# A change to a kernel

A Trainium2 kernel in Tile. Each change is traced through the code before it is run; then its result is given, and at the end why.

## The inputs

From the reference program:

~~~python
D_MODEL = 1024
BATCH = 1
SEQ = 2048
DEPTH = 2
CTX_LEN = 256
GRID_W = 64
HG_HEADS = 4
HG_DK = 64
HG_DV = 64
HG_W = HG_HEADS * HG_DV
MLA_HEADS = 4
MLA_NOPE = 128
MLA_ROPE = 64
MLA_DV = 128
MLA_Q_RANK = 256
MLA_KV_RANK = 128
MLA_QK = MLA_NOPE + MLA_ROPE
MLA_W = MLA_HEADS * MLA_DV
MLA_SCALE = MLA_QK ** -0.5
GLA_HEADS = 4
GLA_DK = 32
GLA_DV = 64
GLA_GATE_RANK = 16
GLA_TAU = 16.0
GLA_W = GLA_HEADS * GLA_DV
MIX_W = HG_W + MLA_W + GLA_W
CHUNK = 64
Q_BLOCK = 128
ROPE_BASE = 10000.0
ROPE_FREQS = MLA_ROPE // 4
NORM_EPS = 1e-6
FORGET_MIN = 1e-6
DEEPNORM_ALPHA = (2 * DEPTH) ** 0.25
DEEPNORM_BETA = (8 * DEPTH) ** -0.25
IN_SPLITS = (HG_HEADS * HG_DK, HG_HEADS * HG_DK, HG_HEADS * HG_DK, HG_W, HG_W,
             MLA_Q_RANK, MLA_KV_RANK, MLA_ROPE, MLA_W,
             GLA_HEADS * GLA_DK, GLA_HEADS * GLA_DK, GLA_W, GLA_GATE_RANK, GLA_GATE_RANK, GLA_W)
IN_W = sum(IN_SPLITS)
kernel_name = "hymba_hgrn2_mla_gla_prefix_trunk"
F32 = jnp.float32
def setup_inputs(seed: int = 0) -> dict:
    key = jax.random.key(seed)
    ks = jax.random.split(key, 19)
    def nrm(k, shape, s):
        return jax.random.normal(k, shape, F32) * s
    D = D_MODEL
    return {
        "x": nrm(ks[0], (BATCH, SEQ, D), 1.0),
        "c": nrm(ks[1], (BATCH, D), 1.0),
        "ctx": nrm(ks[2], (BATCH, CTX_LEN, D), 1.0),
        "c_ctx": nrm(ks[3], (D,), 1.0),
        "w_mod": nrm(ks[4], (DEPTH, D, 3 * D), 0.5 * D ** -0.5),
        "b_mod": nrm(ks[5], (DEPTH, 3 * D), 0.02),
        "w_in": nrm(ks[6], (DEPTH, D, IN_W), D ** -0.5),
        "w_out": nrm(ks[7], (DEPTH, MIX_W, D), DEEPNORM_BETA * MIX_W ** -0.5),
        "ln_g": 1.0 + nrm(ks[8], (DEPTH, D), 0.02),
        "ln_b": nrm(ks[9], (DEPTH, D), 0.02),
        "hg_lb_logits": nrm(ks[10], (DEPTH, 2, HG_HEADS * HG_DK), 0.5),
        "hg_norm_g": 1.0 + nrm(ks[11], (DEPTH, HG_DV), 0.02),
        "mla_q_norm_g": 1.0 + nrm(ks[12], (DEPTH, MLA_Q_RANK), 0.02),
        "mla_kv_norm_g": 1.0 + nrm(ks[13], (DEPTH, MLA_KV_RANK), 0.02),
        "mla_w_uq": nrm(ks[14], (DEPTH, MLA_Q_RANK, MLA_HEADS * MLA_QK), MLA_Q_RANK ** -0.5),
        "mla_w_ukv": nrm(ks[15], (DEPTH, MLA_KV_RANK, MLA_HEADS * (MLA_NOPE + MLA_DV)),
                          MLA_KV_RANK ** -0.5),
        "gla_w_a2": nrm(ks[16], (DEPTH, 2, GLA_GATE_RANK, GLA_HEADS * GLA_DK),
                         GLA_GATE_RANK ** -0.5),
        "gla_b_a": nrm(ks[17], (DEPTH, 2, GLA_HEADS * GLA_DK), 0.1),
        "gla_norm_g": 1.0 + nrm(ks[18], (DEPTH, GLA_DV), 0.02),
    }
def setup_inputs(seed=0):
    import zlib
    import numpy as np
    out = dict(_drawn_inputs(seed))
    spreads = {}
    factors = {'ctx': 8.0,
     'c_ctx': 8.0,
     'b_mod': 8.0,
     'hg_lb_logits': 8.0,
     'hg_norm_g': 8.0,
     'mla_q_norm_g': 8.0,
     'mla_kv_norm_g': 8.0,
     'mla_w_uq': 8.0,
     'mla_w_ukv': 3.131,
     'gla_w_a2': 6.224,
     'gla_b_a': 8.0,
     'gla_norm_g': 8.0}
    for name, (base, spread) in spreads.items():
        noise = np.random.default_rng([zlib.crc32(name.encode()), seed]).standard_normal(out[name].shape)
        drawn = base * np.exp(spread * noise) if base else spread * noise
        out[name] = __import__('jax').numpy.asarray(drawn.astype(out[name].dtype))
    for name, factor in factors.items():
        out[name] = (out[name] * factor).astype(out[name].dtype)
    return out
~~~

## The kernel

This version passes the check below. Parts that the changes do not touch are left out, as marked.

~~~python
from contextlib import ExitStack
import concourse.bass as bass
import concourse.tile as tile
from concourse import mybir
from concourse.masks import make_identity
F32 = mybir.dt.float32
F32R = mybir.dt.float32r
U8 = mybir.dt.uint8
AF = mybir.ActivationFunctionType
ALU = mybir.AluOpType
AX = mybir.AxisListType
PSUM = bass.MemoryType.PSUM
DRAM = bass.MemoryType.DRAM
P = 128
D = 1024
KD = D // P
CTX = 256
NCT = CTX // P
DEPTH = 2
TCOLS = 1024
NCOLS = 2016
ALPHA = float((2 * DEPTH) ** 0.25)
SCALE = float(192.0 ** -0.5)
EPS = 1e-6
FMIN = 1e-6
SEG = 128
def view(ap, offset, dims, parts=None):
    pd = list(ap.ap[0])
    if parts is not None:
        pd[1] = parts
    return bass.AP(ap.tensor, ap.offset + offset, [pd] + [list(d) for d in dims])
class Trunk:
    def __init__(self, ctx, tc, io, nlat):
        self.tc = tc
        self.nc = tc.nc
        self.io = io
        self.nlat = nlat
# ... lines 38 to 45 stand in the diff
            nc.scalar.copy(hi, src)
        else:
            nc.vector.tensor_copy(hi, src)
        if lo_eng == "pool":
            nc.gpsimd.tensor_tensor(lo, src, hi, op=ALU.subtract)
        else:
            nc.vector.tensor_tensor(lo, src, hi, op=ALU.subtract)
    def rsqrt(self, pool, v, n, name):
        r = pool.tile([P, n], F32, tag=name, name=name)
        self.nc.gpsimd.tensor_tensor(r, v, self.mhalf[:, :n], op=ALU.pow)
        return r
    def constants(self):
        nc, io, c = self.nc, self.io, self.cpool
        self.ident = c.tile([P, P], F32, name="ident")
        make_identity(nc, self.ident)
# ... lines 61 to 63 left out
        with self.tc.tile_pool(name="cm", bufs=1) as cm:
            mf = cm.tile([P, 6, 64], F32, name="mf")
            nc.sync.dma_start(out=mf, in_=io["lmask"])
            nc.vector.tensor_copy(self.mask, mf)
    def layer_params(self, l):
        nc, io, tc = self.nc, self.io, self.tc
        S = {}
        c = self.cpool
        S["mod"] = self.dpool.tile([2, 3 * D], F32, name=f"mod{l}")
        S["scT"] = c.tile([P, KD, 2], F32, tag="scT", bufs=2, name=f"scT{l}")
        S["shT"] = c.tile([P, KD, 2], F32, tag="shT", bufs=2, name=f"shT{l}")
        with tc.tile_pool(name=f"mp{l}", bufs=1, reuse_waits="tile") as mp, \
                tc.tile_pool(name=f"mps{l}", bufs=1, reuse_waits="tile", space=PSUM) as ps:
            cs = mp.tile([P, KD, 2], F32, name="cs")
            nc.sync.dma_start(out=cs[:, :, 0], in_=io["c"][0].rearrange("(k p) -> p k", p=P))
            nc.sync.dma_start(out=cs[:, :, 1], in_=io["c_ctx"].rearrange("(k p) -> p k", p=P))
            sg = mp.tile([P, KD, 2], F32, name="sg")
            nc.scalar.activation(sg, cs, AF.Sigmoid)
            sc = mp.tile([P, KD, 2], F32, name="sc")
            nc.vector.tensor_mul(sc, sg, cs)
            bm = mp.tile([2, 3 * D], F32, name="bm")
            nc.scalar.dma_start(out=bm, in_=io["b_mod"][l:l + 1, :].to_broadcast([2, 3 * D]))
            row = mp.tile([2, 3 * D], F32, name="row")
            wm = io["w_mod"][l].rearrange("(k p) n -> p k n", p=P)
            for nb in range(6):
                pm = ps.tile([2, 512], F32, tag="pm", bufs=2, name="pm")
                for kk in range(4):
                    w = mp.tile([P, 2, 512], F32, tag="w", bufs=6, name="w")
                    eng = nc.sync if kk % 2 else nc.scalar
# ... lines 93 to 98 left out
            pt = ps.tile([P, 2 * KD, 2], F32, name="pt")
            for j in range(2 * KD):
                nc.tensor.transpose(pt[:, j, :], row[:, j * P:(j + 1) * P], self.ident[0:2, 0:2])
            nc.vector.tensor_copy(S["shT"], pt[:, 0:KD, :])
            nc.vector.tensor_scalar(S["scT"], pt[:, KD:2 * KD, :], 1.0, None, op0=ALU.add)
            nc.sync.dma_start(out=S["mod"], in_=row)
            if l > 0:
# ... lines 106 to 118 left out
                lb = c.tile([P, 4], F32, tag="lb", name=f"lb{l}")
# ... lines 120 to 122 left out
                oml = c.tile([P, 4], F32, tag="oml", name=f"oml{l}")
# ... lines 124 to 128 left out
            nc.scalar.dma_start(out=uk, in_=io["ukT"][l].rearrange("h d r -> d h r"))
            ur = mp.tile([P, 2, 256], F32, name="ur")
            nc.scalar.dma_start(out=ur, in_=io["uqr"][l].rearrange("(b p) n -> p b n", p=P))
            S["mh"] = c.tile([P, 2, 4, P], F32R, tag="mh", name=f"mh{l}")
            S["ml"] = c.tile([P, 2, 4, P], F32R, tag="ml", name=f"ml{l}")
            for b in range(2):
                pw = ps.tile([P, 4, P], F32, tag="pm", bufs=2, name="pw")
# ... lines 136 to 138 left out
                self.split(S["mh"][:, b], S["ml"][:, b], pw)
            S["urh"] = c.tile([P, 2, 256], F32R, tag="urh", name=f"urh{l}")
            S["url"] = c.tile([P, 2, 256], F32R, tag="url", name=f"url{l}")
            self.split(S["urh"], S["url"], ur)
            S["uv"] = c.tile([P, 4, P], F32, tag="uv", name=f"uv{l}")
            nc.sync.dma_start(out=S["uv"], in_=io["uv"][l].rearrange("r (h d) -> r h d", h=4))
            S["wa2"] = c.tile([32, 2, P], F32, tag="wa2", name=f"wa2{l}")
            nc.vector.memset(S["wa2"], 0.0)
            for d in range(2):
                nc.sync.dma_start(out=S["wa2"][16 * d:16 * d + 16, d, :], in_=io["w_a2"][l, d])
            S["ba"] = c.tile([P, 2], F32, tag="ba", name=f"ba{l}")
            nc.sync.dma_start(out=S["ba"], in_=io["ba_cols"][l])
        d = self.dpool
        nt = self.nt
        S["F"] = d.tile([P, 2, 3, nt], F32, name=f"dF{l}")
        S["K"] = d.tile([P, 2, 2, nt], F32, name=f"dK{l}")
        S["GK"] = d.tile([P, nt], F32, name=f"dGK{l}")
        S["Q"] = d.tile([P, 3, nt], F32, name=f"dQ{l}")
        S["nat"] = d.tile([nt, 1536], F32, name=f"dnat{l}")
        S["cqT"] = d.tile([P, 2, nt], F32, name=f"dcq{l}")
        S["kT"] = d.tile([P, 2, nt], F32, name=f"dkT{l}")
        S["kN"] = d.tile([P, self.ntiles, P], F32, name=f"dkN{l}")
        S["sb"] = d.tile([P, self.ntiles, 2, 3, 64], F32, name=f"dsb{l}")
        S["y"] = d.tile([nt, D], F32, name=f"dy{l}")
        return S
    def xrows(self, l, t):
        if l > 0:
            return self.xs[t * P:(t + 1) * P, :]
        if t < NCT:
# ... lines 168 to 381 stand in the diff
            return slice(s * P + 64 * e, s * P + 64 * e + 64), slice(64 * e, 64 * e + 64), s, h
        r = 64 * e + 32 * (s - 2)
        return slice(2 * P + r, 2 * P + r + 32), slice(r, r + 32), 2, h
    def chunk_products(self, rp, rps, kT, vt, name):
        nc = self.nc
        pk = rps.tile([P, 3, P], F32, tag="mi", name="pk")
        for b in range(3):
            nc.tensor.transpose(pk[:, b, :], kT[:, b, :], self.ident)
        kn = rp.tile([P, 3 * P], F32, tag="kn", bufs=2, name="kn")
        nc.scalar.copy(kn, pk.rearrange("p b n -> p (b n)"))
        pu = rps.tile([P, 2, 512], F32, tag="R", name=name)
        for h in (0, 1, 4, 5, 2, 3, 6, 7):
            ksl, rows, blk, vb = self.head_rows(h)
            for c in range(2):
                cs = slice(64 * c, 64 * c + 64)
                nc.tensor.matmul(pu[rows, c, blk * 64:blk * 64 + 64], kn[cs, ksl],
                                 vt[cs, vb * 64:vb * 64 + 64], start=True, stop=True,
                                 tile_position=(64 * c, rows.start))
        return pu
    def back_states(self, S, rp, rps):
        nc = self.nc
        st = rp.tile([P, 3, 64], F32, tag="sf", bufs=4, name="stb")
        nc.vector.memset(st, 0.0)
        for t in list(range(NCT))[::-1] + list(range(NCT, self.ntiles))[::-1]:
            tk = slice(t * P, (t + 1) * P)
            f = rp.tile([P, 1 + 3 * SEG], F32, tag="fa", bufs=2, name="bf")
            nc.gpsimd.memset(f[:, 0:1], 0.0)
            nc.sync.dma_start(out=f[:, 1:].rearrange("p (b n) -> p b n", b=3), in_=S["F"][:, 1, :, tk])
            k = rp.tile([P, 3, SEG], F32, tag="ka", bufs=2, name="bk")
            nc.scalar.dma_start(out=k[:, 0:2, :], in_=S["K"][:, 1, :, tk])
            nc.scalar.dma_start(out=k[:, 2, :], in_=S["GK"][:, tk])
            vt = rp.tile([P, 512], F32, tag="vg", bufs=2, name="bv")
            nc.sync.dma_start(out=vt, in_=S["nat"][tk, 0:512])
            pe = rp.tile([P, 3 * SEG], F32, tag="qa", name="bpe")
            nc.vector.tensor_tensor_scan(pe, f[:, 0:3 * SEG], self.reset, 0.0, op0=ALU.mult, op1=ALU.max)
            tt = rp.tile([P, 3, SEG // 64], F32, tag="btt", bufs=2, name="btt")
            last = [[SEG, 3], [64, SEG // 64]]
            nc.vector.tensor_tensor(tt, view(pe[:], 63, last), view(f[:], 64, last), op=ALU.mult)
            kf = k.rearrange("p b n -> p (b n)")
            nc.vector.tensor_tensor(kf, kf, pe, op=ALU.mult)
            pu = self.chunk_products(rp, rps, k, vt, "pub")
            for c in (1, 0):
                nc.scalar.dma_start(out=S["sb"][:, t, c], in_=st)
                nst = rp.tile([P, 3, 64], F32, tag="sf", bufs=4, name="stb")
                for b in range(3):
                    nc.vector.scalar_tensor_tensor(
                        out=nst[:, b, :], in0=st[:, b, :], scalar=tt[:, b, c:c + 1],
                        in1=pu[:, c, b * 64:b * 64 + 64], op0=ALU.mult, op1=ALU.add)
                st = nst
            yield
    def recur(self, l, S, rp, rps):
        nc = self.nc
        L3 = 3 * SEG
        L4 = 4 * SEG
        st = rp.tile([P, 3, 64], F32, tag="sf", bufs=4, name="stf")
        nc.vector.memset(st, 0.0)
        for t in range(self.ntiles):
            tk = slice(t * P, (t + 1) * P)
            need = l < DEPTH - 1 or t >= NCT
            fa = rp.tile([P, 2, 3, SEG], F32, tag="fa", bufs=2, name="fa")
            nc.sync.dma_start(out=fa, in_=S["F"][:, :, :, tk])
            ka = rp.tile([P, 2, 3, SEG], F32, tag="ka", bufs=2, name="ka")
            for d in range(2):
# ... lines 445 to 451 stand in the diff
                for e in range(2):
                    for i in range(2):
                        r = 64 * e + 32 * i
                        nc.sync.dma_start(out=qs[r:r + 32, 2 + i, :], in_=S["Q"][r:r + 32, 2, tk])
                sbt = rp.tile([P, 2, 3, 64], F32, tag="sbt", bufs=2, name="sbt")
                nc.scalar.dma_start(out=sbt, in_=S["sb"][:, t])
                qa = rp.tile([P, 2, 4, SEG], F32, tag="qa", name="qa")
                for d in range(2):
                    nc.vector.tensor_tensor(qa[:, 1 - d, 0:3, :], qs[:, 0:3, :], fa[:, d], op=ALU.mult)
                    nc.vector.tensor_tensor(qa[:, 1 - d, 3, :], qs[:, 3, :], fa[:, d, 2, :], op=ALU.mult)
                ksum = rp.tile([P, 3, SEG], F32, tag="km", bufs=2, name="ksum")
                nc.vector.tensor_tensor(ksum, ka[:, 0], ka[:, 1], op=ALU.add)
                acc = rp.tile([P, 2, 256], F32, tag="acc", bufs=2, name="acc")
            ta = fa
            for lv in range(-1, 6):
                c = 1 if lv < 0 else 1 << lv
                if need:
                    if lv < 0:
                        km = ksum
                    else:
                        km = rp.tile([P, 3, SEG], F32, tag="km", bufs=2, name="km")
                        nc.scalar.copy(km.rearrange("p b (a d c) -> p (b a) d c", d=2, c=c),
# ... lines 474 to 479 left out
                kap, tap = ka[:], ta[:]
                if lv < 5 and need:
                    kv = view(kap, 0, [[2 * c, nb], [L3 + c, 2], [1, c]])
                    nc.vector.tensor_tensor(kv, kv, view(tap, 1, [[2, nb], [lt - 1, 2], [0, c]]), op=ALU.mult)
                else:
                    kv = view(kap, 0, [[2 * c, nb], [1, c]])
                    nc.vector.tensor_tensor(kv, kv, view(tap, 1, [[2, nb], [0, c]]), op=ALU.mult)
                if need:
                    qap = qa[:]
                    nq = SEG // (2 * c)
                    for d in range(2):
                        q0 = d * (L4 + c)
                        tb = lt + 1 if d == 0 else 0
# ... lines 493 to 499 left out
                ta = tn
            pu = self.chunk_products(rp, rps, ka[:, 0], vt, "puf")
            sts = []
            for c in range(2):
# ... lines 504 to 509 left out
                st = nst
# ... lines 511 to 513 left out
    def level_scores(self, rps, km, q, c, lv, acc):
        nc = self.nc
        pa = rps.tile([P, 2, 512], F32, tag="R", name="pa")
        for sl in range(4):
            for ch in range(2):
                tk = ch * 64
# ... lines 520 to 535 left out
    def chunk_outputs(self, S, rp, rps, t, acc, qa, vt, sbt, sts):
# ... lines 537 to 540 left out
        po = rps.tile([P, 2, 512], F32, tag="R", name="po")
# ... lines 542 to 560 left out
        ss = rp.tile([P, 8], F32, tag="rss", bufs=2, name="rss")
        nc.vector.tensor_reduce(ss, sq.rearrange("p (h d) -> p h d", d=64), axis=AX.X, op=ALU.add)
        nc.vector.tensor_scalar(ss, ss, 1.0 / 64, EPS, op0=ALU.mult, op1=ALU.add)
        r = self.rsqrt(rp, ss, 8, "rrs")
        o3 = o.rearrange("p (h d) -> p h d", d=64)
        nc.vector.tensor_tensor(o3, o3, r.unsqueeze(2).to_broadcast([P, 8, 64]), op=ALU.mult)
        nc.vector.tensor_mul(o, o, vt[:, 512:1024])
        nc.sync.dma_start(out=S["y"][t * P:(t + 1) * P, 0:512], in_=o)
    def query_group(self, S, ap, aps, t):
# ... lines 570 to 572 left out
        nc.sync.dma_start(out=cq, in_=S["cqT"][:, :, t * P:t * P + 256])
        ch = ap.tile([P, 2, 256], F32R, tag="cqh", name="cqh")
        cl = ap.tile([P, 2, 256], F32R, tag="cql", name="cql")
        self.split(ch, cl, cq)
        G["qh"], G["ql"] = [], []
        for hp in range(2):
# ... lines 579 to 587 left out
                        n += 1
            self.split(qh, ql, pq)
            G["qh"].append(qh)
            G["ql"].append(ql)
        G["rh"], G["rl"] = [], []
        for j in range(2):
            pr = aps.tile([P, 256], F32, tag="mi", name="pr")
            tk = slice(j * P, (j + 1) * P)
            n = 0
            for b in range(2):
                for c, w in ((ch, S["urh"]), (ch, S["url"]), (cl, S["urh"])):
                    nc.tensor.matmul(pr, c[:, b, tk], w[:, b, :], start=(n == 0), stop=(n == 5))
                    n += 1
# ... lines 601 to 607 stand in the diff
            pt = aps.tile([P, 4, P], F32, tag="mi", name="ptq")
            for h in range(4):
                nc.tensor.transpose(pt[:, h, :], qn[:, h].rearrange("p i f -> p (i f)"), self.ident)
            rh = ap.tile([P, 4, P], F32R, tag="rh", bufs=3, name="rh")
            rl = ap.tile([P, 4, P], F32R, tag="rl", bufs=3, name="rl")
            self.split(rh, rl, pt)
            G["rh"].append(rh)
            G["rl"].append(rl)
        return G
    def attend(self, S, K, ap, aps, G, t, j):
        nc = self.nc
        nk = CTX if t < NCT else self.nt
        nch = nk // P
        tk = slice(j * P, (j + 1) * P)
        mg = ap.tile([P, 512], F32, tag="mg", bufs=2, name="mg")
        nc.sync.dma_start(out=mg, in_=S["nat"][t * P:(t + 1) * P, 1024:1536])
        ym = ap.tile([P, 512], F32, tag="ym", bufs=2, name="ym")
        for hp in range(2):
            pexp, rinv = [], []
            for i in range(2):
                h = 2 * hp + i
                sx = ap.tile([P, self.nt], F32, tag="sx", bufs=3, name="sx")
                mx = ap.tile([P, 8], F32, tag="mx", bufs=2, name="mx")
                nb = 0
                for s in range(0, nk, 512):
                    n = min(512, nk - s)
                    pss = aps.tile([P, 512], F32, tag="s", bufs=2, name="pss")
                    ks = slice(s, s + n)
                    nc.tensor.matmul(pss[:, :n], G["qh"][hp][:, i, tk], K["cth"][:, ks], start=True, stop=False)
                    nc.tensor.matmul(pss[:, :n], G["qh"][hp][:, i, tk], K["ctl"][:, ks], start=False, stop=False)
                    nc.tensor.matmul(pss[:, :n], G["ql"][hp][:, i, tk], K["cth"][:, ks], start=False, stop=False)
                    nc.tensor.matmul(pss[:, :n], G["rh"][j][:, h, :], K["ks"][:, ks], start=False, stop=False)
                    nc.tensor.matmul(pss[:, :n], G["rl"][j][:, h, :], K["ks"][:, ks], start=False, stop=True)
                    nc.vector.tensor_scalar(sx[:, ks], pss[:, :n], SCALE, None, op0=ALU.mult, op1=ALU.max,
                                            accum_out=mx[:, nb:nb + 1])
                    nb += 1
                nm = ap.tile([P, 1], F32, tag="nm", bufs=2, name="nm")
                if nb > 1:
                    nc.vector.tensor_reduce(nm, mx[:, :nb], axis=AX.X, op=ALU.max)
# ... lines 647 to 656 left out
            def weigh(kc, ph, pl):
                for c in range(2):
                    ks = slice((kc + c) * P, (kc + c + 1) * P)
                    nc.tensor.matmul(oc, K["cnh"][:, ks], ph[:, c, :], start=(kc + c == 0), stop=False)
                    nc.tensor.matmul(oc, K["cnl"][:, ks], ph[:, c, :], start=False, stop=False)
                for c in range(2):
                    ks = slice((kc + c) * P, (kc + c + 1) * P)
                    nc.tensor.matmul(oc, K["cnh"][:, ks], pl[:, c, :], start=False, stop=(kc + c == nch - 1))
            held = None
            for kc in range(0, nch, 2):
                pt = aps.tile([P, 2, 2, P], F32, tag="pt", bufs=2, name="ptp")
# ... lines 668 to 689 left out
    def mix(self, l, S):
        nc, tc = self.nc, self.tc
        with tc.tile_pool(name=f"ap{l}", bufs=1, reuse_waits="tile") as ap, tc.tile_pool(name=f"rp{l}", bufs=1, reuse_waits="tile") as rp, \
                tc.tile_pool(name=f"aps{l}", bufs=1, reuse_waits="tile", space=PSUM) as ps:
# ... lines 694 to 703 left out
                nc.vector.tensor_tensor(K["ks"][64:128, ks], raw[1][64:128, ks], K["ks"][64:128, ks],
                                        op=ALU.subtract)
# ... lines 706 to 742 left out
    def output(self, l, S):
        nc, io, tc = self.nc, self.io, self.tc
        last = l == DEPTH - 1
        with tc.tile_pool(name=f"op{l}", bufs=1, reuse_waits="tile") as op, \
                tc.tile_pool(name=f"ops{l}", bufs=1, reuse_waits="tile", space=PSUM) as ps:
# ... lines 748 to 761 left out
            for t in range(NCT if last else 0, self.ntiles):
                who = 1 if t < NCT else 0
# ... lines 764 to 766 left out
                xt = op.tile([P, D], F32, tag="xt", bufs=2, name="xto")
# ... lines 768 to 770 left out
                for q in range(2):
                    pt = ps.tile([P, 4, P], F32, tag="tr", bufs=3, name="pty")
# ... lines 773 to 777 left out
                for n in range(2):
                    cs = slice(n * 512, (n + 1) * 512)
                    pz = ps.tile([P, 512], F32, tag="pz", bufs=4, name="pzo")
# ... lines 781 to 786 left out
                st = op.tile([P, 2, 6], F32, tag="sto", bufs=2, name="sto")
                for i in range(2):
                    nc.vector.bn_stats(st[:, i, :], z[:, i * 512:(i + 1) * 512])
                mv = op.tile([P, 2], F32, tag="mvo", bufs=2, name="mvo")
                nc.vector.bn_aggr(mv, st)
                ve = op.tile([P, 1], F32, tag="veo", bufs=2, name="veo")
                nc.vector.tensor_scalar(ve, mv[:, 1:2], EPS, None, op0=ALU.add)
                rs = self.rsqrt(op, ve, 1, "rso")
                nc.vector.scalar_tensor_tensor(out=z, in0=z, scalar=mv[:, 0:1], in1=lng,
                                               op0=ALU.subtract, op1=ALU.mult)
                nc.vector.scalar_tensor_tensor(out=z, in0=z, scalar=rs, in1=lnb, op0=ALU.mult, op1=ALU.add)
                if last:
                    nc.sync.dma_start(out=io["out"][0][(t - NCT) * P:(t - NCT + 1) * P, :], in_=z)
                else:
                    nc.sync.dma_start(out=self.xs_next[rows, :], in_=z)
    def run(self):
        tc = self.tc
        self.xs = None
        for l in range(DEPTH):
# ... lines 806 to 808 left out
            if l < DEPTH - 1:
                self.xs_next = self.dpool.tile([self.nt, D], F32, name=f"xs{l}")
            self.output(l, S)
            if l < DEPTH - 1:
                self.xs = self.xs_next
def host_arrays(i):
    import numpy as np
    g = {k: np.asarray(v) for k, v in i.items()}
    depth = g["w_in"].shape[0]
    nlat = g["x"].shape[1]
    cuts = np.cumsum([0, 256, 256, 256, 256, 256, 256, 128, 64, 512, 128, 128, 256, 16, 16, 256])
    names = ["hq", "hff", "hfb", "hi", "hgate", "mcq", "mckv", "mkr", "mgate", "gq", "gk", "gv", "gaf", "gab", "ggate"]
    col = {n: np.arange(cuts[j], cuts[j + 1]) for j, n in enumerate(names)}
    def heads(a, b):
        r = []
        for e in range(2):
            for s in range(4):
                h, src = (2 * s + e, a) if s < 2 else (2 * e + s - 2, b)
                r.append(src[64 * h:64 * h + 64])
        return np.concatenate(r)
# ... lines 829 to 835 stand in the diff
    hg, gl = g["hg_norm_g"], g["gla_norm_g"]
    lb = g["hg_lb_logits"].reshape(depth, 2, 2, 128)
    f = np.float32
    pos_r = np.repeat(np.arange(nlat // 64, dtype=f), 64)
    pos_c = np.tile(np.arange(64, dtype=f), nlat // 64)
    inv = f(1.0) / (f(10000.0) ** (np.arange(16, dtype=f) / f(16)))
    ang = (np.stack([pos_r, pos_c], -1)[:, :, None] * inv).astype(np.float64)
    cs, sn = np.cos(ang).astype(f), np.sin(ang).astype(f)
    j = np.arange(64)
    masks = []
    for lv in range(6):
        c = 1 << lv
        same = (j[:, None] // (2 * c)) == (j[None, :] // (2 * c))
        masks.append(same & ((j[:, None] // c) != (j[None, :] // c)))
    mask = np.stack(masks, 1).astype(np.float32)
    arrays = {
        "x": g["x"], "c": g["c"], "ctx": g["ctx"], "c_ctx": g["c_ctx"], "w_mod": g["w_mod"], "b_mod": g["b_mod"],
        "w_in": g["w_in"][:, :, order], "w_out": g["w_out"][:, yorder, :], "ln_g": g["ln_g"], "ln_b": g["ln_b"],
        "lb_cols": lb.transpose(3, 0, 1, 2).reshape(128, depth, 4),
        "gcat": np.concatenate([hg, hg, gl, gl, hg, hg, gl, gl], 1),
        "gq": g["mla_q_norm_g"], "gkv": g["mla_kv_norm_g"],
# ... lines 857 to 859 left out
        "rope": np.stack([np.stack([cs, cs], 2).reshape(nlat, 64), np.stack([-sn, sn], 2).reshape(nlat, 64)], 1),
# ... lines 861 to 863 left out
def build(nc, arrays, nlat):
    io = {}
    for name, a in arrays.items():
        io[name] = nc.dram_tensor(f"in_{name}_dram", a.shape, mybir.dt.from_np(a.dtype), kind="ExternalInput").ap()
    io["out"] = nc.dram_tensor("out_0_dram", (1, nlat, D), F32, kind="ExternalOutput").ap()
    with tile.TileContext(nc) as tc, ExitStack() as ctx:
        Trunk(ctx, tc, io, nlat).run()
# ... lines 871 to 878 left out
~~~

## The check

Each version is built for the chip and then run in the instruction-level simulator with its race detector on. The run must end, and the outputs must be finite and agree with the reference within bounds. A version can fail by a data race, a semaphore race, a deadlock, NaN or inf, wrong values, a read of memory that it has not written, or a refusal by the build. The simulator fills memory that was never written with NaN and refuses most reads of bytes that still belong to an earlier tile. Tile gives a tile its slot at its first write; tiles of one tag take their slots in the order in which the code first writes them, while other ready work may be reordered; a deadlock over slots is found when the kernel is built. The race detector takes semaphore waits and drains, with what follows from them, as order. Queue order serves between TensorE's matmuls and transposes, except in the row-tile case below; on another engine it does not order a compute instruction's write after an earlier compute instruction's read, whatever the distance. It also counts as data races, when nothing orders them, two engines on one PSUM bank and 32-partition quadrant, reads included; two matmuls from different row tiles of one tiling mode into one bank and quadrant; and two Pool instructions in which different Q7 cores both read or both write the same 16 partitions, the cores being counted from each operand's start partition. A wait on an engine's compute instruction covers its earlier compute instructions. Most reads of SBUF or PSUM bytes last written under another tensor's name are refused, padding included.

## Change 1, to the kernel above

~~~diff
--- before.py
+++ after.py
@@ -38,8 +38,13 @@
         self.nt = CTX + nlat
         self.ntiles = self.nt // P
         self.cpool = ctx.enter_context(tc.tile_pool(name="cpool", bufs=1))
+        self.npool = 0
         self.dpool = ctx.enter_context(tc.tile_pool(name="dpool", bufs=1, space=DRAM))
         self.constants()
+    def pool(self, ctx, psum=False):
+        self.npool += 1
+        kw = dict(space=PSUM) if psum else {}
+        return ctx.enter_context(self.tc.tile_pool(name=f"pool{self.npool}", bufs=1, reuse_waits="tile", **kw))
     def split(self, hi, lo, src, hi_eng="act", lo_eng="dve"):
         nc = self.nc
         if hi_eng == "act":
@@ -168,214 +173,222 @@
             return self.io["ctx"][0][t * P:(t + 1) * P, :]
         return self.io["x"][0][(t - NCT) * P:(t - NCT + 1) * P, :]
     def project(self, l, S):
-        nc, io, tc = self.nc, self.io, self.tc
-        TBT = 6
-        blocks = []
-        t = 0
-        while t < self.ntiles:
-            n = min(TBT, self.ntiles - t)
-            blocks.append((t, n))
-            t += n
-        with tc.tile_pool(name=f"pp{l}", bufs=1, reuse_waits="tile") as pp, \
-                tc.tile_pool(name=f"pps{l}", bufs=1, reuse_waits="tile", space=PSUM) as ps:
+        nc, io = self.nc, self.io
+        with ExitStack() as ctx:
+            R = {nm: self.pool(ctx) for nm in ("h", "ln", "w", "lat", "out")}
+            ps = self.pool(ctx, psum=True)
             for nm, n in (("gcat", 512), ("gq", 256), ("gkv", 128)):
-                S[nm] = pp.tile([P, n], F32, name=nm)
+                S[nm] = R["out"].tile([P, n], F32, name=nm)
                 nc.scalar.dma_start(out=S[nm], in_=io[nm][l:l + 1, :].to_broadcast([P, n]))
-            for t0, n in blocks:
-                self.project_block(l, S, pp, ps, t0, n)
-    def project_block(self, l, S, pp, ps, t0, ntl):
+            npair = self.ntiles // 2
+            for p0 in range(0, npair, 3):
+                self.project_block(l, S, R, ps, list(range(p0, min(p0 + 3, npair))))
+    def normed_pair(self, l, S, R, ps, pr):
+        nc = self.nc
+        ln = R["ln"]
+        who = 1 if 2 * pr < NCT else 0
+        xn = []
+        for j in range(2):
+            xt = ln.tile([P, D], F32, tag="xt", bufs=3, name="xt")
+            nc.sync.dma_start(out=xt, in_=self.xrows(l, 2 * pr + j))
+            st = ln.tile([P, 2, 6], F32, tag="st", bufs=2, name="st")
+            for i in range(2):
+                nc.vector.bn_stats(st[:, i, :], xt[:, i * 512:(i + 1) * 512])
+            mv = ln.tile([P, 2], F32, tag="mv", bufs=2, name="mv")
+            nc.vector.bn_aggr(mv, st)
+            ve = ln.tile([P, 1], F32, tag="ve", bufs=2, name="ve")
+            nc.vector.tensor_scalar(ve, mv[:, 1:2], EPS, None, op0=ALU.add)
+            rs = self.rsqrt(ln, ve, 1, "rs")
+            nc.vector.tensor_scalar(xt, xt, mv[:, 0:1], rs, op0=ALU.subtract, op1=ALU.mult)
+            xn.append(xt)
+        hf = ln.tile([P, KD, 256], F32, tag="hf", name="hf")
+        for kp in range(KD // 2):
+            pt = ps.tile([P, 2, 2, P], F32, tag="tr", bufs=2, name="pt")
+            for i in range(2):
+                k = 2 * kp + i
+                for j in range(2):
+                    nc.tensor.transpose(pt[:, i, j, :], xn[j][:, k * P:(k + 1) * P], self.ident)
+            for i in range(2):
+                k = 2 * kp + i
+                nc.scalar.activation(hf[:, k, :], pt[:, i].rearrange("p j n -> p (j n)"), AF.Identity,
+                                     bias=S["shT"][:, k, who:who + 1], scale=S["scT"][:, k, who:who + 1])
+        hh = R["h"].tile([P, KD, 256], F32R, tag="hh", bufs=4, name="hh")
+        hl = R["h"].tile([P, KD, 256], F32R, tag="hl", bufs=4, name="hl")
+        self.split(hh, hl, hf, hi_eng="dve")
+        return hh, hl
+    def project_block(self, l, S, R, ps, pairs):
         nc, io = self.nc, self.io
-        TB = ntl * P
-        TBM = 6 * P
-        hh = pp.tile([P, KD, TBM], F32R, tag="hh", name="hh")
-        hl = pp.tile([P, KD, TBM], F32R, tag="hl", name="hl")
-        for pr in range(ntl // 2):
-            who = 1 if t0 + 2 * pr < NCT else 0
-            xn = []
-            for j in range(2):
-                t = t0 + 2 * pr + j
-                xt = pp.tile([P, D], F32, tag="xt", bufs=3, name="xt")
-                nc.sync.dma_start(out=xt, in_=self.xrows(l, t))
-                st = pp.tile([P, 2, 6], F32, tag="st", bufs=2, name="st")
-                for i in range(2):
-                    nc.vector.bn_stats(st[:, i, :], xt[:, i * 512:(i + 1) * 512])
-                mv = pp.tile([P, 2], F32, tag="mv", bufs=2, name="mv")
-                nc.vector.bn_aggr(mv, st)
-                ve = pp.tile([P, 1], F32, tag="ve", bufs=2, name="ve")
-                nc.vector.tensor_scalar(ve, mv[:, 1:2], EPS, None, op0=ALU.add)
-                rs = self.rsqrt(pp, ve, 1, "rs")
-                nc.vector.tensor_scalar(xt, xt, mv[:, 0:1], rs, op0=ALU.subtract, op1=ALU.mult)
-                xn.append(xt)
-            hf = pp.tile([P, KD, 256], F32, tag="hf", name="hf")
-            for kp in range(KD // 2):
-                pt = ps.tile([P, 2, 2, P], F32, tag="tr", bufs=2, name="pt")
-                for i in range(2):
-                    k = 2 * kp + i
-                    for j in range(2):
-                        nc.tensor.transpose(pt[:, i, j, :], xn[j][:, k * P:(k + 1) * P], self.ident)
-                for i in range(2):
-                    k = 2 * kp + i
-                    nc.scalar.activation(hf[:, k, :], pt[:, i].rearrange("p j n -> p (j n)"), AF.Identity,
-                                         bias=S["shT"][:, k, who:who + 1],
-                                         scale=S["scT"][:, k, who:who + 1])
-            cols = slice(pr * 256, pr * 256 + 256)
-            self.split(hh[:, :, cols], hl[:, :, cols], hf, hi_eng="dve")
+        h = {pr: self.normed_pair(l, S, R, ps, pr) for pr in pairs}
+        need = [pr for pr in pairs if l < DEPTH - 1 or 2 * pr >= NCT]
         wsrc = io["w_in"][l].rearrange("(k p) n -> p k n", p=P)
         def weights(c0, n):
-            wh = pp.tile([P, KD, 512], F32R, tag="wh", bufs=2, name="wh")
-            wl = pp.tile([P, KD, 512], F32R, tag="wl", bufs=2, name="wl")
-            for kk in range(4):
-                w = pp.tile([P, 2, 512], F32, tag="wraw", bufs=3, name="wraw")
-                eng = nc.sync if kk % 2 else nc.scalar
-                eng.dma_start(out=w[:, :, :n], in_=wsrc[:, 2 * kk:2 * kk + 2, c0:c0 + n])
-                ks = slice(2 * kk, 2 * kk + 2)
+            wh = R["w"].tile([P, KD, 256], F32R, tag="wh", bufs=2, name="wh")
+            wl = R["w"].tile([P, KD, 256], F32R, tag="wl", bufs=2, name="wl")
+            for kk in range(2):
+                w = R["w"].tile([P, 4, 256], F32, tag="wraw", bufs=3, name="wraw")
+                ks = slice(4 * kk, 4 * kk + 4)
+                (nc.sync if kk else nc.scalar).dma_start(out=w[:, :, :n], in_=wsrc[:, ks, c0:c0 + n])
                 self.split(wh[:, ks, :n], wl[:, ks, :n], w[:, :, :n], lo_eng="pool")
             return wh, wl
-        wh, wl = weights(TCOLS + 1536, 480)
-        zaT = pp.tile([32, TBM], F32, tag="zaT", name="zaT")
-        for j in range(ntl):
-            pj = self.nat_matmul(ps, hh, hl, wh, wl, j, 480)
-            self.latents(l, S, pp, ps, pj, t0 + j, zaT[:, j * P:(j + 1) * P])
-        self.gla_decay(S, pp, ps, zaT, t0 * P, TB)
-        subs = [(s, min(384, TB - s)) for s in range(0, TB, 384)]
-        tsl = slice(t0 * P, t0 * P + TB)
-        def stage():
-            return pp.tile([P, TBM], F32, tag="stg", bufs=3, name="stg")
-        def t_matmul(wh, wl, b, s, n):
-            pj = ps.tile([P, 512], F32, tag="pj", bufs=4, name="pj")
-            w = slice(b * P, (b + 1) * P)
-            for k in range(KD):
-                nc.tensor.matmul(pj[:, :n], wh[:, k, w], hh[:, k, s:s + n], start=(k == 0), stop=False)
-                nc.tensor.matmul(pj[:, :n], wh[:, k, w], hl[:, k, s:s + n], start=False, stop=False)
-                nc.tensor.matmul(pj[:, :n], wl[:, k, w], hh[:, k, s:s + n], start=False, stop=(k == KD - 1))
+        def natural(pr, w, n):
+            pj = ps.tile([P, 2, 256], F32, tag="pj", bufs=4, name="pj")
+            for j in range(2):
+                tk = slice(j * P, (j + 1) * P)
+                for k in range(KD):
+                    for a, b in ((0, 0), (0, 1), (1, 0)):
+                        nc.tensor.matmul(pj[:, j, :n], h[pr][a][:, k, tk], w[b][:, k, :n],
+                                         start=(k == 0 and a + b == 0), stop=(k == KD - 1 and a == 1))
             return pj
-        for g in range(2):
-            wh, wl = weights(g * 512, 512)
-            for b in range(4):
-                cb = g * 4 + b
-                sa = stage()
-                sb = stage() if 2 <= cb < 6 else None
-                for s, n in subs:
-                    pj = t_matmul(wh, wl, b, s, n)
-                    o = sa[:, s:s + n]
-                    if cb < 2:
-                        nc.scalar.activation(o, pj[:, :n], AF.Silu)
-                    elif cb < 6:
-                        nc.scalar.activation(o, pj[:, :n], AF.Sigmoid)
-                        nc.scalar.activation(sb[:, s:s + n], pj[:, :n], AF.Sigmoid, scale=-1.0)
-                    elif cb == 6:
-                        nc.scalar.mul(o, pj[:, :n], float(32.0 ** -0.5))
-                    else:
-                        nc.vector.tensor_copy(o, pj[:, :n])
-                if cb < 2:
-                    nc.sync.dma_start(out=S["Q"][:, cb, tsl], in_=sa[:, :TB])
-                elif cb < 6:
-                    d, bl = (cb - 2) // 2, cb % 2
-                    col = 2 * d + bl
+        def transposed(pr, w):
+            pj = ps.tile([P, 2, 256], F32, tag="pj", bufs=4, name="pj")
+            for j in range(2):
+                cs = slice(j * P, (j + 1) * P)
+                for k in range(KD):
+                    for a, b in ((0, 0), (1, 0), (0, 1)):
+                        nc.tensor.matmul(pj[:, j, :], w[b][:, k, cs], h[pr][a][:, k, :],
+                                         start=(k == 0 and a + b == 0), stop=(k == KD - 1 and b == 1))
+            return pj
+        def stage(i=0):
+            return R["out"].tile([P, 2, 256], F32, tag="stg", bufs=4, name="stg")
+        w = weights(TCOLS + 1536, 224)
+        zaT = R["lat"].tile([32, 3, 256], F32, tag="zaT", name="zaT")
+        for i, pr in enumerate(pairs):
+            self.key_latents(S, R["lat"], ps, natural(pr, w, 224), pr, zaT[:, i, :])
+        self.gla_decay(S, R["lat"], ps, zaT, pairs)
+        w = weights(TCOLS + 1760, 256)
+        for pr in need:
+            self.query_latents(S, R["lat"], ps, natural(pr, w, 256), pr)
+        for g in range(4):
+            w = weights(g * 256, 256)
+            for pr in (need if g == 0 else pairs):
+                tk = slice(pr * 256, pr * 256 + 256)
+                pj = transposed(pr, w)
+                o = stage()
+                if g == 0:
+                    nc.scalar.activation(o, pj, AF.Silu)
+                    nc.sync.dma_start(out=S["Q"][:, 0:2, tk], in_=o)
+                elif g < 3:
+                    d = g - 1
+                    o2 = stage()
+                    nc.scalar.activation(o, pj, AF.Sigmoid)
+                    nc.scalar.activation(o2, pj, AF.Sigmoid, scale=-1.0)
                     if "lb" in S:
-                        nc.vector.tensor_scalar(sa[:, :TB], sa[:, :TB], S["oml"][:, col:col + 1],
-                                                S["lb"][:, col:col + 1], op0=ALU.mult, op1=ALU.add)
-                        nc.vector.tensor_scalar(sb[:, :TB], sb[:, :TB], S["oml"][:, col:col + 1], None,
-                                                op0=ALU.mult)
-                    nc.vector.tensor_scalar(sa[:, :TB], sa[:, :TB], FMIN, None, op0=ALU.max)
-                    nc.sync.dma_start(out=S["F"][:, d, bl, tsl], in_=sa[:, :TB])
-                    nc.scalar.dma_start(out=S["K"][:, d, bl, tsl], in_=sb[:, :TB])
-                elif cb == 6:
-                    nc.sync.dma_start(out=S["Q"][:, 2, tsl], in_=sa[:, :TB])
+                        for b in range(2):
+                            col = 2 * d + b
+                            nc.vector.tensor_scalar(o[:, b], o[:, b], S["oml"][:, col:col + 1],
+                                                    S["lb"][:, col:col + 1], op0=ALU.mult, op1=ALU.add)
+                            nc.vector.tensor_scalar(o2[:, b], o2[:, b], S["oml"][:, col:col + 1], None, op0=ALU.mult)
+                    nc.vector.tensor_scalar(o, o, FMIN, None, op0=ALU.max)
+                    nc.sync.dma_start(out=S["F"][:, d, 0:2, tk], in_=o)
+                    nc.scalar.dma_start(out=S["K"][:, d, 0:2, tk], in_=o2)
                 else:
-                    nc.sync.dma_start(out=S["GK"][:, tsl], in_=sa[:, :TB])
-        for g in range(3):
-            wh, wl = weights(TCOLS + g * 512, 512)
-            for j in range(ntl):
-                t = t0 + j
-                pj = self.nat_matmul(ps, hh, hl, wh, wl, j, 512)
-                o = pp.tile([P, 512], F32, tag="sn", bufs=3, name="sn")
-                if g == 0:
+                    nc.scalar.mul(o[:, 0], pj[:, 0], float(32.0 ** -0.5))
+                    nc.scalar.copy(o[:, 1], pj[:, 1])
+                    nc.sync.dma_start(out=S["Q"][:, 2, tk], in_=o[:, 0])
+                    nc.scalar.dma_start(out=S["GK"][:, tk], in_=o[:, 1])
+        for g in range(6):
+            w = weights(TCOLS + g * 256, 256)
+            for pr in (pairs if g < 2 else need):
+                pj = natural(pr, w, 256)
+                o = stage()
+                if g < 2:
                     nc.vector.tensor_copy(o, pj)
                 else:
                     nc.scalar.activation(o, pj, AF.Silu)
-                    if g == 1:
-                        nc.vector.tensor_mul(o, o, S["gcat"])
-                nc.sync.dma_start(out=S["nat"][t * P:(t + 1) * P, g * 512:(g + 1) * 512], in_=o)
-    def nat_matmul(self, ps, hh, hl, wh, wl, j, n):
-        nc = self.nc
-        pj = ps.tile([P, 512], F32, tag="pj", bufs=4, name="pj")
-        tk = slice(j * P, (j + 1) * P)
-        for k in range(KD):
-            nc.tensor.matmul(pj[:, :n], hh[:, k, tk], wh[:, k, :n], start=(k == 0), stop=False)
-            nc.tensor.matmul(pj[:, :n], hh[:, k, tk], wl[:, k, :n], start=False, stop=False)
-            nc.tensor.matmul(pj[:, :n], hl[:, k, tk], wh[:, k, :n], start=False, stop=(k == KD - 1))
-        return pj
-    def rope(self, pool, out, src, t, nh):
-        nc = self.nc
-        tbl = pool.tile([P, 2, 64], F32, tag="ropt", bufs=2, name="ropt")
-        nc.scalar.dma_start(out=tbl, in_=self.io["rope"][(t - NCT) * P:(t - NCT + 1) * P, :, :])
-        ct, sn = tbl[:, 0, :], tbl[:, 1, :]
+                    if g < 4:
+                        gc = S["gcat"][:, (g - 2) * 256:(g - 1) * 256]
+                        nc.vector.tensor_tensor(o, o, gc.unsqueeze(1).to_broadcast([P, 2, 256]), op=ALU.mult)
+                dst = S["nat"][pr * 256:pr * 256 + 256, g * 256:(g + 1) * 256]
+                nc.sync.dma_start(out=dst.rearrange("(j p) n -> p j n", p=P), in_=o)
+    def rope(self, pool, out, src, t, per_tile):
+        nc = self.nc
+        n = src.shape[1]
+        nt = n if per_tile else 1
+        tbl = pool.tile([P, 2, 2, 64], F32, tag="ropt", bufs=2, name="ropt")
+        r0 = (t - NCT) * P
+        nc.scalar.dma_start(out=tbl[:, :, 0:nt, :],
+                            in_=self.io["rope"][r0:r0 + nt * P].rearrange("(j p) c f -> p c j f", p=P))
+        def table(c):
+            return tbl[:, c, 0:nt, :] if per_tile else tbl[:, c, 0:1, :].to_broadcast([P, n, 64])
         ta = pool.tile([P, 4, 64], F32, tag="ropa", bufs=2, name="ropa")
         tb = pool.tile([P, 4, 64], F32, tag="ropb", bufs=2, name="ropb")
-        nc.vector.tensor_tensor(ta[:, :nh, :], src, ct.unsqueeze(1).to_broadcast([P, nh, 64]), op=ALU.mult)
-        s4 = src.rearrange("p h (a b f) -> p h a b f", a=2, b=2)
-        t4 = tb[:, :nh, :].rearrange("p h (a b f) -> p h a b f", a=2, b=2)
-        n4 = sn.rearrange("p (a b f) -> p a b f", a=2, b=2)
-        for b in range(2):
-            for a in range(2):
-                nc.vector.tensor_tensor(t4[:, :, a, b, :], s4[:, :, a, 1 - b, :],
-                                        n4[:, a, b, :].unsqueeze(1).to_broadcast([P, nh, 16]), op=ALU.mult)
+        nc.vector.tensor_tensor(ta[:, :n, :], src, table(0), op=ALU.mult)
+        sn = table(1)
+        for a in range(2):
+            for b in range(2):
+                d = slice(32 * a + 16 * b, 32 * a + 16 * b + 16)
+                o = slice(32 * a + 16 * (1 - b), 32 * a + 16 * (1 - b) + 16)
+                nc.vector.tensor_tensor(tb[:, :n, d], src[:, :, o], sn[:, :, d], op=ALU.mult)
         for i in range(2):
-            nc.vector.tensor_tensor(out[:, :, i, :], ta[:, :nh, :], tb[:, :nh, :], op=ALU.add)
-    def latents(self, l, S, pp, ps, pj, t, zaT):
-        nc = self.nc
-        jk = pp.tile([P, 256], F32, tag="jk", name="jk")
-        ss = pp.tile([P, 2], F32, tag="ss", bufs=2, name="ss")
-        nc.scalar.activation(jk, pj[:, 0:256], AF.Square, accum_out=ss[:, 0:1])
-        nc.scalar.activation(jk[:, 0:128], pj[:, 256:384], AF.Square, accum_out=ss[:, 1:2])
-        v = pp.tile([P, 2], F32, tag="ssv", bufs=2, name="ssv")
-        nc.vector.tensor_scalar(v[:, 0:1], ss[:, 0:1], 1.0 / 256, EPS, op0=ALU.mult, op1=ALU.add)
-        nc.vector.tensor_scalar(v[:, 1:2], ss[:, 1:2], 1.0 / 128, EPS, op0=ALU.mult, op1=ALU.add)
-        r = self.rsqrt(pp, v, 2, "rs2")
-        nt = pp.tile([P, 512], F32, tag="ltn", bufs=2, name="ltn")
-        nc.vector.scalar_tensor_tensor(out=nt[:, 0:256], in0=pj[:, 0:256], scalar=r[:, 0:1], in1=S["gq"],
-                                       op0=ALU.mult, op1=ALU.mult)
-        nc.vector.scalar_tensor_tensor(out=nt[:, 256:384], in0=pj[:, 256:384], scalar=r[:, 1:2], in1=S["gkv"],
-                                       op0=ALU.mult, op1=ALU.mult)
-        kd = nt[:, 384:512].rearrange("p (h i f) -> p h i f", h=1, i=2)
-        kr = pj[:, 384:448].rearrange("p (h f) -> p h f", h=1)
+            nc.vector.tensor_tensor(out[:, :, i, :], ta[:, :n, :], tb[:, :n, :], op=ALU.add)
+    def rms(self, pool, pj, n, tag):
+        nc = self.nc
+        jk = pool.tile([P, 256], F32, tag="jk", name="jk")
+        ss = pool.tile([P, 2], F32, tag="ss", bufs=2, name="ss")
+        for j in range(2):
+            nc.scalar.activation(jk[:, :n], pj[:, j, 0:n], AF.Square, accum_out=ss[:, j:j + 1])
+        nc.vector.tensor_scalar(ss, ss, 1.0 / n, EPS, op0=ALU.mult, op1=ALU.add)
+        return self.rsqrt(pool, ss, 2, tag)
+    def key_latents(self, S, pp, ps, pj, pr, zaT):
+        nc = self.nc
+        t = 2 * pr
+        r = self.rms(pp, pj, 128, "rsk")
+        cn = pp.tile([P, 2, P], F32, tag="ltn", bufs=2, name="ltn")
+        for j in range(2):
+            nc.vector.scalar_tensor_tensor(out=cn[:, j, :], in0=pj[:, j, 0:128], scalar=r[:, j:j + 1], in1=S["gkv"],
+                                           op0=ALU.mult, op1=ALU.mult)
+        kd = pp.tile([P, 2, 2, 64], F32, tag="lkd", bufs=2, name="lkd")
         if t >= NCT:
-            self.rope(pp, kd, kr, t, 1)
+            self.rope(pp, kd, pj[:, :, 128:192], t, True)
         else:
             for i in range(2):
-                nc.vector.tensor_copy(kd[:, :, i, :], kr)
-        zn = pp.tile([P, 32], F32, tag="zn", bufs=2, name="zn")
-        nc.vector.tensor_copy(zn, pj[:, 448:480])
+                nc.vector.tensor_copy(kd[:, :, i, :], pj[:, :, 128:192])
+        zn = pp.tile([P, 2, 32], F32, tag="zn", bufs=2, name="zn")
+        nc.vector.tensor_copy(zn, pj[:, :, 192:224])
         pt = ps.tile([P, 4, P], F32, tag="tr", bufs=2, name="ptl")
-        for i in range(4):
-            nc.tensor.transpose(pt[:, i, :], nt[:, i * P:(i + 1) * P], self.ident)
-        pz = ps.tile([32, P], F32, tag="tz", name="pz")
-        nc.tensor.transpose(pz, zn, self.ident)
-        tk = slice(t * P, (t + 1) * P)
+        pz = ps.tile([32, 2, P], F32, tag="tz", name="pz")
+        for j in range(2):
+            nc.tensor.transpose(pt[:, j, :], cn[:, j, :], self.ident)
+            nc.tensor.transpose(pt[:, 2 + j, :], kd[:, j].rearrange("p i f -> p (i f)"), self.ident)
+            nc.tensor.transpose(pz[:, j, :], zn[:, j, :], self.ident)
         tt = pp.tile([P, 4, P], F32, tag="ltt", bufs=2, name="ltt")
         nc.scalar.copy(tt, pt)
-        nc.scalar.dma_start(out=S["cqT"][:, :, tk], in_=tt[:, 0:2, :])
-        nc.sync.dma_start(out=S["kT"][:, :, tk], in_=tt[:, 2:4, :])
-        nc.sync.dma_start(out=S["kN"][:, t, :], in_=nt[:, 256:384])
-        nc.scalar.copy(zaT, pz)
-    def gla_decay(self, S, pp, ps, zaT, tok0, TB):
-        nc = self.nc
+        nc.scalar.copy(zaT, pz.rearrange("p j n -> p (j n)"))
+        tk = slice(pr * 256, pr * 256 + 256)
+        nc.sync.dma_start(out=S["kT"][:, :, tk], in_=tt.rearrange("p (c j) n -> p c (j n)", c=2))
+        nc.scalar.dma_start(out=S["kN"][:, t:t + 2, :], in_=cn)
+    def query_latents(self, S, pp, ps, pj, pr):
+        nc = self.nc
+        r = self.rms(pp, pj, 256, "rsq")
+        cn = pp.tile([P, 2, 256], F32, tag="lqn", name="lqn")
+        for j in range(2):
+            nc.vector.scalar_tensor_tensor(out=cn[:, j, :], in0=pj[:, j, :], scalar=r[:, j:j + 1], in1=S["gq"],
+                                           op0=ALU.mult, op1=ALU.mult)
+        pt = ps.tile([P, 2, 2, P], F32, tag="tr", bufs=2, name="ptl")
+        for b in range(2):
+            for j in range(2):
+                nc.tensor.transpose(pt[:, b, j, :], cn[:, j, b * P:(b + 1) * P], self.ident)
+        tt = pp.tile([P, 2, 256], F32, tag="ltt", bufs=2, name="ltt")
+        nc.scalar.copy(tt, pt.rearrange("p b j n -> p b (j n)"))
+        nc.scalar.dma_start(out=S["cqT"][:, :, pr * 256:pr * 256 + 256], in_=tt)
+    def gla_decay(self, S, pp, ps, zaT, pairs):
+        nc = self.nc
+        n = len(pairs)
         for d in range(2):
-            xs = pp.tile([P, 6 * P], F32, tag="stg", bufs=3, name="gxs")
-            ab = pp.tile([P, 6 * P], F32, tag="stg", bufs=3, name="gab")
-            for s in range(0, TB, 384):
-                n = min(384, TB - s)
-                px = ps.tile([P, 512], F32, tag="pj", bufs=4, name="px")
-                nc.tensor.matmul(px[:, :n], S["wa2"][:, d, :], zaT[:, s:s + n], start=True, stop=True)
-                nc.vector.tensor_scalar(xs[:, s:s + n], px[:, :n], S["ba"][:, d:d + 1], None, op0=ALU.add)
-            x, a = xs[:, :TB], ab[:, :TB]
+            xs = pp.tile([P, 3, 256], F32, tag="gxs", name="gxs")
+            a = pp.tile([P, 3, 256], F32, tag="gab", name="gab")
+            for i in range(n):
+                px = ps.tile([P, 256], F32, tag="pj", bufs=4, name="px")
+                nc.tensor.matmul(px, S["wa2"][:, d, :], zaT[:, i, :], start=True, stop=True)
+                nc.vector.tensor_scalar(xs[:, i, :], px, S["ba"][:, d:d + 1], None, op0=ALU.add)
+            x, a = xs[:, :n, :], a[:, :n, :]
             nc.vector.scalar_tensor_tensor(out=a, in0=x, scalar=-1.0, in1=x, op0=ALU.mult, op1=ALU.max)
             nc.scalar.activation(a, a, AF.Exp, scale=-1.0)
             nc.scalar.activation(a, a, AF.Ln, bias=1.0)
             nc.vector.scalar_tensor_tensor(out=a, in0=x, scalar=0.0, in1=a, op0=ALU.min, op1=ALU.subtract)
             nc.scalar.activation(a, a, AF.Exp, scale=1.0 / 16.0)
-            nc.sync.dma_start(out=S["F"][:, d, 2, tok0:tok0 + TB], in_=a)
+            dst = S["F"][:, d, 2, pairs[0] * 256:(pairs[-1] + 1) * 256]
+            nc.sync.dma_start(out=dst.rearrange("p (i n) -> p i n", n=256), in_=a)
     def head_rows(self, h):
         e, s = divmod(h, 4)
         if s < 2:
@@ -445,7 +458,8 @@
                 nc.scalar.dma_start(out=ka[:, d, 0:2, :], in_=S["K"][:, d, :, tk])
                 nc.scalar.dma_start(out=ka[:, d, 2, :], in_=S["GK"][:, tk])
             vt = rp.tile([P, 1024], F32, tag="vg", bufs=2, name="vg")
-            nc.sync.dma_start(out=vt, in_=S["nat"][tk, 0:1024])
+            nv = 1024 if need else 512
+            nc.sync.dma_start(out=vt[:, :nv], in_=S["nat"][tk, 0:nv])
             if need:
                 qs = self.qs[t % 2]
                 nc.sync.dma_start(out=qs[:, 0:2, :], in_=S["Q"][:, 0:2, tk])
@@ -601,7 +615,7 @@
             qn = ap.tile([P, 4, 2, 64], F32, tag="qn", name="qn")
             src = pr.rearrange("p (h f) -> p h f", h=4)
             if t >= NCT:
-                self.rope(ap, qn, src, t + j, 4)
+                self.rope(ap, qn, src, t + j, False)
             else:
                 for i in range(2):
                     nc.vector.tensor_copy(qn[:, :, i, :], src)
@@ -829,7 +843,7 @@
     order = np.concatenate([
         col["hq"], col["hff"], col["hfb"], col["gq"], col["gk"],
         heads(col["hi"], col["gv"]), heads(col["hgate"], col["ggate"]), col["mgate"],
-        col["mcq"], col["mckv"], col["mkr"], col["gaf"], col["gab"]])
+        col["mckv"], col["mkr"], col["gaf"], col["gab"], col["mcq"]])
     yorder = np.concatenate([heads(np.arange(256), np.arange(768, 1024)), np.arange(256, 768)])
     uq = g["mla_w_uq"].reshape(depth, 256, 4, 192)
     ukv = g["mla_w_ukv"].reshape(depth, 128, 4, 256)
~~~

### Trace

1. The hunks in order.
 - Hunk 1 adds `self.npool` and `pool()`, which opens pools named `pool1`, `pool2` and so on, in SBUF or PSUM.
 - Hunk 2 rewrites `project`, `project_block`, `rope`, the latents and `gla_decay`. Work now goes by pairs of tiles, with weight groups of 256 columns. PSUM tags are `tr`, `pj` and `tz`; SBUF tags include `hh`, `hl`, `wh`, `wl`, `stg`, `lkd` and `ropt`. The last layer skips context-only outputs.
 - Hunk 3 makes the `vg` load 512 or 1024 columns wide.
 - Hunk 4 changes the `rope` call in `query_group`.
 - Hunk 5 moves `mcq` to the end of the input columns.

2. Do the columns still agree? `hq, hff, hfb, gq, gk` fill 0..1023. Then `hi+gv`, `hgate+ggate` and `mgate` fill 1024..2559. `mckv, mkr, gaf, gab` take 128+64+16+16 = 224 from 2560, which is `TCOLS + 1536`. `mcq` starts at 2784, which is `TCOLS + 1760`, and ends at 3040 = 1024 + 2016. `key_latents` reads 0:128, 128:192 and 192:224, so it stays inside the 224 columns written. The order holds.

3. Are the pair loops complete? With `ntiles` = 18, `npair` is 9 and the blocks are [0,1,2], [3,4,5], [6,7,8]. `NCT` = 2, so pair 0 is exactly the context and no pair straddles `who` or `t >= NCT`. `zaT[:, i, :]` is filled for i = 0..2 before `gla_decay` reads it.

4. Do two accumulation groups in one `pj` bank spoil each other? `pj` is [P,2,256] fp32, 2048 bytes, one bank. In `natural` the nine-step pattern for j=0 begins with `start` at k=0, a=b=0 and ends with `stop` at k=7, a=1, the last of (0,0),(0,1),(1,0). Only then does j=1 start. The Trainium skill's PSUM page says that a first matmul clears the bits of the whole bank but not the data. Group j=0 adds nothing after that, so its sums survive. `transposed` orders (0,0),(1,0),(0,1) and stops at b=1, also the last. Both compute hi·hi + hi·lo + lo·hi.

5. PSUM space: `tr` 2, `pj` 4 and `tz` 1 make 7 of 8 banks. `pz` is [32,2,128], 1024 bytes, and fits its bank. `px` under `pj` is 1024 bytes.

6. SBUF in `project`: `hh` and `hl` take 4 × 8192 each, 65536 against 49152 before. `wh` and `wl` fall from 65536 to 32768. `wraw` stays at 12288. The latent pool takes about 27 KB, `stg` 8192 and the constants 3584. The sum is near the previous one. In `mix`, `ropt` grows from 2 × 512 to 2 × 1024 bytes. That total cannot be formed from printed lines, and the growth is 1 KiB.

7. Can slots lock up? Within a block three `hh` are live of four. The next block's first pair takes the fourth, and its second waits on readers that all precede it in code. `stg` needs two at once, `o` and `o2`, of four; its last readers are the DMAs that immediately follow. `xt` holds two live of three. `hf` and `zaT` have one slot, and their last readers come before the next first write. No reader needs a later tile of its own tag, so no cycle is visible.

8. Does the new `rope` calculate the same thing? For keys, `src` is `pj[:, :, 128:192]`, n=2 and per_tile is true. `tbl` is [P, c, j, 64], loaded with row (j p), so `tbl[:, 0, j]` is the cosine for tile j. For a=0, b=0, `d` is 0:16 and `o` is 16:32; for b=1 they swap; a=1 adds 32. This is the old index `1 - b`. For queries, `nt` = 1 and the table is broadcast to four heads, reading only `0:1`, which was written. Each multiplication has one PSUM input and one SBUF input, which the PSUM page allows on VectorE.

9. Is the table's DMA legal? For `nt` = 2 the source `"(j p) c f -> p c j f"` has element steps p 128, c 64, j 16384, f 1. None of them merge, while the SBUF side is a contiguous run of 256. That is a four-dimensional source with contiguous 64-element runs, and the SBUF partition remains dim 0. The printed DMAs of the passing kernel merge to three or fewer; `S["F"][:, :, :, tk]` merges d with b, for instance. The Trainium skill does not say how many dimensions a plain DMA copy may keep, so this stays open as a risk of a build refusal.

10. Are the latents laid out as their readers expect? `pt[:, j]` takes `cn` of tile j and `pt[:, 2 + j]` takes `kd`. The view `"p (c j) n -> p c (j n)"` then puts c=0 (latent) and c=1 (rope) over 256 tokens, the old order in `kT`. `kN` gets the normalized `cn` for tiles t and t+1. In `query_latents`, `pt[:, b, j]` becomes `cqT[:, b, (j n)]`. In `rms` both `ss` columns share one width n, 128 for keys and 256 for queries, and both columns are written before the scaling.

11. Does `gla_decay` stay right? `px` is `wa2` with K = 32 times `zaT[:, i, :]`, the same row tile as before. The chain on `a` is unchanged. The destination spans `pairs[0]*256` to `(pairs[-1]+1)*256`, 768 tokens in three groups, matching `a[:, :3, :]`.

12. Can the last layer read DRAM that is no longer written? At l=1, pair 0 skips `Q[:, 0:2]`, `cqT` and `nat` columns 512:1536. `recur` reads `Q` only under `need`. Its `vt` load now takes `nv` = 512 when `need` is false, and `chunk_products` uses `vb * 64` below 512. `back_states` reads `0:512`. Those closed reads are covered by g = 0, 1, run over all `pairs`. `K`, `F`, `GK` and `kT` are written for all pairs too. `query_group` and `attend` read `cqT` and `nat[.., 1024:1536]`, and their caller in lines 706 to 742 is left out. `output` starts at `NCT` when `last`, so last-layer context rows of `y` have no use there.

13. The `nat` groups: g=0,1 copy `hi+gv`; g=2,3 apply Silu and multiply by `gcat` at (g-2)*256; g=4,5 apply Silu only. Destination columns are g*256, so the gates land in 512:1024 and `mgate` in 1024:1536, as before. The DMA view `(j p) n -> p j n` matches `o`.

14. Races: `pj` is read by ScalarE (Square) and VectorE in `key_latents`. All are ordinary tile accesses with no manual synchronization, and Tile serializes two engines on one bank of a tensor. In `project_block`, GpSimd in `split` works only on `wraw`, `wh` and `wl` in SBUF, so there it never meets PSUM.

15. Weighing: arithmetic, layout, flags and slots agree. The riskiest new accesses are the skipped last-layer context data, closed in `recur` by `nv = 1024 if need else 512`, and the four-dimensional table load, which no printed line refutes or closes. A build refusal there would come first if it came. The forecast is a pass, with that load as the main doubt.

Verdict before the run: it passes the check (chance of passing: 62 in 100).

### Result

The version passed the check.

## Why change 1 passed

A near version produced NaN or inf:

~~~text
NonfiniteError: dnat1_23872 has 65536 nan elements, 50%
~~~

From that version to this one:

~~~diff
--- before.py
+++ after.py
@@ -459,5 +459,6 @@
                 nc.scalar.dma_start(out=ka[:, d, 2, :], in_=S["GK"][:, tk])
             vt = rp.tile([P, 1024], F32, tag="vg", bufs=2, name="vg")
-            nc.sync.dma_start(out=vt, in_=S["nat"][tk, 0:1024])
+            nv = 1024 if need else 512
+            nc.sync.dma_start(out=vt[:, :nv], in_=S["nat"][tk, 0:nv])
             if need:
                 qs = self.qs[t % 2]
~~~

The change stops writing part of `S["nat"]`. In `project_block` the loop `for pr in (pairs if g < 2 else need)` skips pair 0 from g = 2 on at l=1, because `need` leaves it out: `2 * pr >= NCT` is 0 >= 2, which is false. Context rows of `dnat1` then hold only columns 0 to 511 (g = 0 and 1); 512 to 1535 are never written.

`recur` still visits every tile. Its load is cut to match by `nv = 1024 if need else 512`. With l=1 and t < 2, `need` is false, so it reads `0:512`. `chunk_products` uses only `vb * 64`, below 512; `back_states` likewise reads `0:512`. The gate columns 512 to 1023 are used in `chunk_outputs`, which likely runs only under `need`; its call is left out.

The near version loads `S["nat"][tk, 0:1024]` for each tile. On a context tile that is 128 × 1024 = 131072 elements, of which 512 × 128 = 65536 were never written. The message gives 65536, 50%, on `dnat1`. Its one difference is the width of this load. That unwritten memory holds NaN is the check's stated rule. The kernel before the change was safe with 1024 because it wrote all of `nat` for every tile.

On a chip. No chip run of this version is shown, and a pass in the simulator leaves that open.

The trace in hindsight. The forecast was right. Step 12 decided it: it found the skipped columns 512:1536, the load with `nv` = 512 and the writers of the remaining columns. Step 4 is false in "the nine-step pattern": the loop makes 8 × 3 = 24 matmuls per group, with the start and stop it names correct. Step 9 is false in "None of them merge": on the source, p at step 128 over c at step 64 with count 2 folds, since 2 × 64 = 128. The run settles step 9's doubt, as the table load was accepted by the build, and step 6's space in `mix`, which could not be formed. For `cqT` and `nat[.., 1024:1536]`, step 12 left the caller open as left out.

To carry over. When a change skips writing rows or columns of a DRAM buffer for some tiles, check every load of that buffer for the same tiles, at its full width and not just the columns later used.
